# A change to a kernel

A Trainium2 kernel in Tile. Each change is traced through the code before it is run; then its result is given, and at the end why.

## The inputs

From the reference program:

~~~python
D_MODEL = 1024
BATCH = 1
SEQ = 256
DEPTH = 2
N_MEM = 256
HEAD_DIM = 64
ROPE_THETA = 500000.0
ROPE_FRACTION = 4
RMS_EPS = 1e-6
NEG_INF = -1e30
TINY = 1e-20
DSA_HEADS = 8
DSA_IDX_HEADS = 8
DSA_IDX_DIM = 32
DSA_TOPK = 256
DSA_QBLOCK = 128
MOBA_HEADS = 8
MOBA_BLOCK = 256
MOBA_TOPK = 3
MOBA_QBLOCK = 32
NSA_HEADS = 16
NSA_GROUPS = 4
NSA_CMP_LEN = 32
NSA_CMP_STRIDE = 16
NSA_SEL_LEN = 64
NSA_SEL_TOPK = 16
NSA_WINDOW = 512
NSA_QBLOCK = 32
NSA_FORCE = 1e4
MEM_HEADS = 4
MEM_HEAD_DIM = 128
D_FF = ((8 * D_MODEL + 3 * 256 - 1) // (3 * 256)) * 256
AB_SIZES = (DSA_HEADS * HEAD_DIM, HEAD_DIM, HEAD_DIM, DSA_IDX_HEADS * DSA_IDX_DIM, DSA_IDX_DIM, DSA_IDX_HEADS, MOBA_HEADS * HEAD_DIM, MOBA_HEADS * HEAD_DIM, MOBA_HEADS * HEAD_DIM)
AB_WIDTH = sum(AB_SIZES)
AB_MIX_WIDTH = (DSA_HEADS + MOBA_HEADS) * HEAD_DIM
C_SIZES = (NSA_HEADS * HEAD_DIM,) + (NSA_GROUPS * HEAD_DIM,) * 6 + (NSA_HEADS * 3,)
C_WIDTH = sum(C_SIZES)
C_MIX_WIDTH = NSA_HEADS * HEAD_DIM
~~~

The reference program's inputs, by name, type and shape:

~~~text
x: float32 [1, 256, 1024]
mem: float32 [1, 256, 1024]
positions: int32 [1, 256]
norm_mix: float32 [2, 1024]
norm_mem: float32 [2, 1024]
norm_mem_src: float32 [2, 1024]
norm_ffn: float32 [2, 1024]
ab_w_in: float32 [1, 1024, 2472]
ab_w_out: float32 [1, 1024, 1024]
dsa_q_norm: float32 [1, 64]
dsa_k_norm: float32 [1, 64]
moba_q_norm: float32 [1, 64]
moba_k_norm: float32 [1, 64]
nsa_w_in: float32 [1, 1024, 2608]
nsa_w_out: float32 [1, 1024, 1024]
nsa_q_norm: float32 [1, 64]
nsa_kcmp_norm: float32 [1, 64]
nsa_ksel_norm: float32 [1, 64]
nsa_kwin_norm: float32 [1, 64]
nsa_cmp_pos_k: float32 [1, 32, 64]
nsa_cmp_pos_v: float32 [1, 32, 64]
nsa_cmp_w1_k: float32 [1, 2048, 64]
nsa_cmp_w2_k: float32 [1, 64, 64]
nsa_cmp_w1_v: float32 [1, 2048, 64]
nsa_cmp_w2_v: float32 [1, 64, 64]
mem_w_q: float32 [2, 1024, 512]
mem_w_kv: float32 [2, 1024, 1024]
mem_w_o: float32 [2, 512, 1024]
mem_q_norm: float32 [2, 128]
mem_k_norm: float32 [2, 128]
ffn_w_in: float32 [2, 1024, 5632]
ffn_w_out: float32 [2, 2816, 1024]
~~~

## The kernel

This version passes the check below. Parts that the changes do not touch are left out, as marked.

~~~python
import math
from contextlib import ExitStack
import concourse.bass as bass
import concourse.tile as tile
from concourse import mybir
from concourse._compat import with_exitstack
F32 = mybir.dt.float32
F32R = mybir.dt.float32r
I32 = mybir.dt.int32
AF = mybir.ActivationFunctionType
OP = mybir.AluOpType
AX = mybir.AxisListType
P = 128
D = 1024
KD = D // P
SEQ = 256
NT = SEQ // P
# ... lines 18 to 25 left out
DSA_TOP = min(256, SEQ // 4)
G, HG = 4, 4
NCMP = (SEQ - 32) // 16 + 1
# ... lines 29 to 48 left out
NSLAB = 23
TAPS = 8
class Op:
# ... lines 52 to 55 left out
    def best(self):
        if self.deps is None:
            self.deps = [self.est.after(e, outs, ins) for e, outs, ins, _, _ in self.ways]
        r = []
        for d, w in zip(self.deps, self.ways):
            t = max(d, self.est.clk[w[0]], self.est.clk["port"] if self.est.locks(w[0], w[1], w[2]) else 0.0)
            r.append((t + w[3], t, w))
        return min(r, key=lambda q: q[0] + (SHY if q[2][0] == "V" else 0.0))
    def issue(self):
        e, outs, ins, cost, f = self.best()[2]
        self.est.issue(e, outs, ins, cost)
# ... lines 67 to 69 left out
class Steps:
# ... lines 71 to 73 left out
    def spawn(self, g, rank=2):
        self.n += 1
        self.new.append([rank, self.n, g, None])
    def go(self, th):
        for r in th[2]:
            th[3] = r
            if isinstance(r, Op):
                self.ops.append(th)
                return
            if not r():
                self.conds.append(th)
                return
    def run(self):
        while True:
# ... lines 88 to 102 left out
            for th in self.ops:
                _, t, w = th[3].best()
                by.setdefault(w[0], []).append((t, th))
            best = None
            for l in by.values():
                t0 = min(t for t, _ in l) + WAIT
                q = min(((th[0]() if callable(th[0]) else th[0], t, th[1], th) for t, th in l if t <= t0), key=lambda q: q[:3])
                if best is None or q[1] < best[1]:
                    best = q
            th = best[3]
            self.est.now = max(self.est.now, th[3].best()[1])
            self.ops.remove(th)
            th[3].issue()
            self.go(th)
class Est:
# ... lines 118 to 123 stand in the diff
    @staticmethod
    def span(ap):
        d = ap.ap
        lo = ap.offset % max(d[0][0], 1)
        return ap.tensor.name, lo, lo + sum(abs(s) * (n - 1) for s, n in d[1:]) + 1
    def when(self, ap, tab, e="", raw=True):
        k, lo, hi = self.span(ap)
        return max([t + HOP.get(g + e, 0.0) * (raw or e != g) for a, b, t, g in tab.get(k, ())
                    if a < hi and lo < b or raw and g == "PE" != e], default=0.0)
    def end(self, ap):
        return max([t + HOP.get(e + "PE", 0.0) for tab in (self.wr, self.rd) for _, _, t, e in tab.get(self.span(ap)[0], ())], default=0.0)
# ... lines 135 to 138 left out
    def note(self, ap, tab, t, e, over=True):
# ... lines 140 to 143 left out
        l.append((lo, hi, t, e))
    def after(self, e, outs, ins):
# ... lines 146 to 148 left out
        for a in outs:
# ... lines 150 to 152 left out
    def locks(e, outs, ins):
        if e == "V":
            big = [a for a in ins if a.shape[1:] != [1] and tuple(a.shape[1:]) != (1,)]
            return len(big) > 1 and not any(bass.MemoryType.PSUM in str(a.space) for a in (*big, *outs))
        return e == "G"
    def issue(self, e, outs, ins, cost):
        lock = self.locks(e, outs, ins)
        t = max(self.clk[e], self.after(e, outs, ins), self.clk["port"] if lock else 0.0)
        if e == "PE":
            w = int(t / 3.413)
            c = cost * (1 if self.busy.get(w - 1, 0.0) > 1.26 else 2)
            n = 1
            for d in outs[0].shape[1:]:
# ... lines 166 to 171 stand in the diff
            self.clk["port"] = t
        for a in ins:
            self.note(a, self.rd, t, e)
        for a in outs:
            self.note(a, self.wr, t, e)
    class Engine:
        def __init__(self, est, n, e):
            self.est, self.n, self.e = est, n, e
        def __getattr__(self, name):
            f = getattr(self.e, name)
            def call(*a, **k):
                aps = [v for v in (*a, *k.values()) if hasattr(v, "tensor")]
                outs, ins = [aps[0]], aps[1:]
                if name == "tensor_tensor_reduce":
                    outs.append(aps[-1])
                    ins = aps[1:-1]
                elif k.get("accum_out") is not None:
                    outs.append(k["accum_out"])
                    ins = [v for v in ins if v is not k["accum_out"]]
                def do():
                    return f(*a, **{q: v() if q in ("start", "stop") and callable(v) else v for q, v in k.items()})
                return Op(self.est, [(self.n, outs, ins, self.cost(name, a, k, outs, ins), do)])
            return call
        def cost(self, name, a, k, outs, ins):
            n = 1
            for d in (ins[0] if name in ("tensor_reduce", "max") else outs[0]).shape[1:]:
                n *= d
            if self.n == "PE":
# ... lines 200 to 208 stand in the diff
            if self.n == "V":
                two = name in ("tensor_copy", "tensor_scalar", "memset") and not any(bass.MemoryType.PSUM in str(v.space) for v in ins)
                ptr = name != "tensor_copy" and any(hasattr(v, "tensor") and len(v.shape) == 2 and v.shape[1] == 1
                                                    for v in (*a[1:], *k.values())) and n > 1
                if name == "reciprocal":
                    return 0.065 + n * 0.0064
                return 0.065 + n / (1920 if two else 960) + 0.065 * ptr
            if name == "tensor_tensor":
                thin = any(s == 0 and m > 1 for v in ins for s, m in v.ap)
                return 0.3 + 0.165 * n if k["op"] == OP.pow else 0.15 + (0.00166 if thin else 0.0021) * n
            return 0.09 + n * 0.001
class Slots:
# ... lines 221 to 227 left out
    def take(self, shape, dt=F32):
        i = min(self.open, key=self.idle)
        self.open.remove(i)
        t = self.pool.tile(shape, dt, name=f"{self.name}{i}", tag=f"{self.name}{i}", bufs=1)
        if i in self.last:
            self.est.follow(self.last[i], t)
        def free():
            self.open.append(i)
            self.last[i] = t
        return t, free
    def get(self, shape, dt=F32):
        yield self.ready
        return self.take(shape, dt)
@with_exitstack
def trunk(ctx: ExitStack, tc: tile.TileContext, I, out):
    nc = tc.nc
    est = Est(nc)
    V, S, T, PO = est.eng["V"], est.eng["S"], est.eng["PE"], est.eng["G"]
    clk = est.clk
    cp = ctx.enter_context(tc.tile_pool(name="const", bufs=1))
    wp = ctx.enter_context(tc.tile_pool(name="weights", bufs=1))
    hp = ctx.enter_context(tc.tile_pool(name="acts", bufs=1))
    tp = ctx.enter_context(tc.tile_pool(name="tmp", bufs=1))
    pp = ctx.enter_context(tc.tile_pool(name="psum", bufs=1, space=bass.MemoryType.PSUM))
# ... lines 252 to 267 left out
    spawn = ck.spawn
    MM, SP, TP, PV = Slots(est, pp, "mm", 2), Slots(est, pp, "sp", 2), Slots(est, pp, "tp", 2), Slots(est, pp, "po", 2)
    SL = Slots(est, hp, "slab", NSLAB)
    T2, T4, SN, PT = Slots(est, tp, "t2", 4), Slots(est, tp, "t4", 2), Slots(est, tp, "sn", 3), Slots(est, tp, "pt", 2)
    RP = Slots(est, tp, "rope", 3)
    GV = Slots(est, tp, "gv", 2)
# ... lines 274 to 276 left out
    def has(k, n=1):
        return lambda: flags.get(k, 0) >= n
    def tiny(n, name="tiny"):
        return tp.tile([P, n], F32, name=name, tag="tiny", bufs=96)
# ... lines 281 to 294 left out
    def plan_block(key, w, col, n, K, base=0):
        plan_at[key] = len(plan)
        for k0 in range(0, K, 2):
            plan.append((w, col, n, base + k0))
    def load(i, lag=2.0):
        if i < len(plan):
            w, col, n, k0 = plan[i]
            raw, free = RW.take([P, 2, 512])
# ... lines 303 to 307 left out
    class Unit:
        def __init__(self, i):
            n = plan[i][2]
            hl, self.free = WS.take([P, 2, 2, 512], F32R)
# ... lines 312 to 316 left out
    def pusher():
        for i in range(len(plan)):
# ... lines 319 to 321 left out
            at[0] = i
            yield move(u.hi, raw[:, :, :n])
            yield V.tensor_tensor(u.lo, raw[:, :, :n], u.hi.bitcast(F32), op=OP.subtract)
            rfree()
            units.append(u)
            load(i + RAWS)
    at = [0]
# ... lines 329 to 335 stand in the diff
    for L in range(2):
# ... lines 337 to 343 stand in the diff
        plan_block((L, "mv"), I["mem_w_kv"][L], 512, 512, KD)
        for p in range(2):
            for c in (0, 1):
                plan_block((L, "mo", p, c), I["mem_w_o"][L], 512 * c, 512, 2, 2 * p)
        for j, (c, n) in enumerate(FB):
            plan_block((L, "g", j), I["ffn_w_in"][L], c, n, KD)
            plan_block((L, "u", j), I["ffn_w_in"][L], DFF + c, n, KD)
        plan_at[L, "fo"] = len(plan)
        for k in range(0, KF - 2 * LASTC, 2):
            for c in (0, 512):
                plan.append((I["ffn_w_out"][L], c, 512, k))
        for c in (0, 512):
            for k in range(KF - 2 * LASTC, KF, 2):
                plan.append((I["ffn_w_out"][L], c, 512, k))
# ... lines 358 to 384 left out
    gps, f = TP.take([P, 512])
# ... lines 386 to 389 left out
    cm = cp.tile([P, SEQ], F32, name="cm")
    cmi = cp.tile([P, SEQ], F32, name="cmi")
    cmn = cp.tile([P, NT, NCMP], F32, name="cmn")
    sT = gT[:, 64:NG]
    kv = cp.tile([P, 7], F32, name="kv")
# ... lines 395 to 398 left out
    def tables():
# ... lines 400 to 417 left out
        yield V.tensor_tensor(ang, ang, turn, op=OP.max)
        yield V.tensor_scalar(ang, ang, -1.0, math.pi / 2, op0=OP.mult, op1=OP.add)
        yield S.activation(cos, ang, AF.Sin)
        yield has(("mix0", 0), 2)
        nsin = cp.tile([P, NT, HALF], F32, name="nsin")
        yield V.tensor_scalar(nsin, sin, -1.0, None, op0=OP.mult)
        for j, (qi, ki) in enumerate([(0, 1), (2, 3), (4, 5), (4, 6), (4, 7), (8, 10), (9, 11)]):
            yield V.tensor_mul(kv[:, j:j + 1], sT[:, qi:qi + 1], sT[:, ki:ki + 1])
        for b in (0, 64):
            yield V.memset(kv[b:b + ROT, 0:4], 1.0)
        yield V.tensor_scalar(kv[:, 0:4], kv[:, 0:4], -1.0, None, op0=OP.mult)
        gp3, f = yield from TP.get([P, 512])
        own, of = yield from SL.get([NG, 7, ROT])
# ... lines 431 to 450 left out
        yield PO.affine_select(cmn, cmn, pattern=[[P, NT], [-16, NCMP]], compare_op=OP.is_ge, fill=NEG, base=-31,
                         channel_multiplier=1)
        yield V.tensor_scalar(cmi, cm, -1.0, None, op0=OP.mult)
        done("tables")
    def pow_half(o, i):
        n = i.shape[-1]
        yield PO.tensor_tensor(o, i, mhalf[:i.shape[0], :n], op=OP.pow)
    def rope(q, H, a, b, half):
        uw, f = yield from RP.get([P, 2, H, 2, half])
        u, w = uw[:, 0], uw[:, 1]
        qv = q[:, :, :2 * half].rearrange("p h (a b) -> p h a b", a=2)
        yield tt(u, qv, a[:, None, :, :].to_broadcast([P, H, 2, half]), op=OP.mult)
        for h in range(2):
            yield tt(w[:, :, h, :], qv[:, :, 1 - h, :], b[:, None, h, :].to_broadcast([P, H, half]), op=OP.mult)
        yield tt(qv, u, w, op=OP.add)
# ... lines 466 to 470 left out
    def mm3(o, hh, hl, whi, wlo, start, stop):
        yield T.matmul(o, hh, whi, start=start, stop=False)
        yield T.matmul(o, hh, wlo, start=False, stop=False)
        yield T.matmul(o, hl, whi, start=False, stop=stop)
        done("mm")
    def gemm(key, t, h, K, ev, need=None, part=None):
        yield MM.ready
        ps, free = MM.take([P, 512])
        for k0 in range(0, K, 2):
            u = yield from unit(plan_at[key] + k0 // 2)
            if need and k0 % 4 == 0:
                yield has(need[0], need[1] + 1 + k0 // 4)
            for j in range(2):
                a, b = h(k0 + j)
                c, n = part or (0, u.n)
                yield from mm3(ps[:, :n], a, b, u.hi[:, j, c:c + n], u.lo[:, j, c:c + n], k0 + j == 0, k0 + j == K - 1)
                if j and c + n == u.n:
                    u.used()
        spawn(ev(ps[:, :n], free, t))
    def both(key, h, K, ev):
# ... lines 491 to 497 stand in the diff
        v = hp.tile([P, 1], F32, name=f"v{n}{t}")
        r = hp.tile([P, 1], F32, name=f"r{n}{t}")
        yield V.tensor_tensor(v, ss[:, 0:1], ss[:, 1:2], op=OP.add)
        yield V.tensor_scalar(v, v, 1.0 / D, EPS, op0=OP.mult, op1=OP.add)
        yield from pow_half(r, v)
        return v, r
    def evac_gain(ps, free, hi, lo, gain):
# ... lines 505 to 508 left out
        yield tt(lo, v, hi.bitcast(F32), op=OP.subtract)
        vf()
    vr = {}
    def norm(key, t, col, ver):
        gain = gT[:, col:col + KD]
        for h in range(2):
            yield has(("x", t, h), ver)
            xs = x[t][:, 512 * h:512 * h + 512]
            ps, f = yield from TP.get([P, 512])
            for k in range(4):
                yield T.transpose(ps[:, k * P:(k + 1) * P], xs[:, k * P:(k + 1) * P], ident)
# ... lines 520 to 527 stand in the diff
        return vr[key, t]
    def residual(c):
        def ev(ps, free, t):
            xs = x[t][:, 512 * c:512 * c + 512]
            yield V.tensor_tensor(xs, ps, xs, op=OP.add)
            free()
            done(("x", t, c))
        return ev
    def inv_rms(ps, H, dh, v, mul, add_k, r):
        sq, f = yield from T2.get([P, H, dh])
        yield S.activation(sq.rearrange("p h d -> p (h d)"), ps, AF.Square)
        ss = tiny(H, "hss")
        yield V.tensor_reduce(ss, sq, axis=AX.X, op=OP.add)
# ... lines 541 to 543 left out
        yield V.tensor_scalar(ss, ss, mul, e, op0=OP.mult, op1=OP.add)
# ... lines 545 to 570 left out
    def scores(t, sp, spf, items, mask, gate, sn, snf, pv, fin):
# ... lines 572 to 575 left out
        for i, (c0, r) in enumerate(items):
            mx = tiny(1, "mx")
            yield V.tensor_tensor_reduce(sn[:, i * nk:(i + 1) * nk], sp[:, c0:c0 + nk], mask[:, SEQ - nk:], r, 3e38,
                                   OP.add, OP.min, mx)
            ms.append(mx)
        spf()
        sm = tiny(n, "sm")
        for i, mx in enumerate(ms):
            e = sn[:, i * nk:(i + 1) * nk]
            yield S.activation(e, e, AF.Exp, bias=mx, scale=-1.0, accum_out=sm[:, i:i + 1])
# ... lines 586 to 604 left out
        yield V.tensor_scalar(r, s, TINY, None, op0=OP.max)
# ... lines 606 to 608 left out
    def split(ps, free, hi, lo):
        yield move(hi, ps)
        yield V.tensor_tensor(lo, ps, hi.bitcast(F32), op=OP.subtract)
        free()
    def finish(po, pof, t, half):
        hi, f1 = yield from SL.get([P, 4, P], F32R)
        lo, f2 = yield from SL.get([P, 4, P], F32R)
        yield from split(po, pof, hi, lo)
# ... lines 617 to 626 stand in the diff
        rq = {(j, t): hp.tile([P, 8], F32, name=f"rq{j}{t}") for j in range(2) for t in range(NT)}
        bias = {}
        def ev_small(ps, free, t):
            v, r = yield from root("mix0", t)
            c, cf = yield from T2.get([P, 512])
            yield S.activation(c[:, :424], ps, AF.Copy)
            sq = tp.tile([P, HD], F32, name="sqk", tag="sqk", bufs=2)
            ss = tiny(1, "ssk")
# ... lines 635 to 639 left out
            yield has("tables")
# ... lines 641 to 646 left out
            di = tp.tile([P, 4, ID], F32, name="di", tag="dk", bufs=4)
# ... lines 648 to 658 left out
            for j in range(2):
                iqT[t, j] = yield from SL.get([P, 4, P], F32R)
# ... lines 661 to 663 left out
                o = iqT[t, j][0].rearrange("p a b -> p (a b)")
                yield move(o, tps)
                yield V.tensor_tensor(o[64:], tps[64:], o[64:].bitcast(F32), op=OP.subtract)
                f()
            dqf()
            done(("iqT", t))
            k = c[:, :HD].rearrange("p (h d) -> p h d", h=1)
            yield V.tensor_scalar(k, k, rk, 8.0, op0=OP.mult, op1=OP.mult)
            yield from rope(k, 1, ra[:, t, 1], rb[:, t, 1], HALF)
# ... lines 673 to 687 stand in the diff
                        yield T.matmul(sp[:, i * SEQ:(i + 1) * SEQ], iqT[t, (h0 + i) // 4][0][:, (h0 + i) % 4, :], ikT,
                                 start=True, stop=True)
                    rl, rf = yield from SN.get([P, 2, SEQ])
                    yield S.activation(rl[:, :, :nk], sp.rearrange("p (a b) -> p a b", a=2)[:, :, :nk], AF.Relu)
                    f()
                    for i in range(2):
                        hh = h0 + i
                        s = rl[:, i, :nk]
                        if hh == 0:
                            yield V.tensor_scalar(acc[:, :nk], s, iw[:, t, 0:1], None, op0=OP.mult)
                        else:
                            yield V.scalar_tensor_tensor(acc[:, :nk], s, iw[:, t, hh:hh + 1], acc[:, :nk], op0=OP.mult, op1=OP.add)
                    rf()
                for j in range(2):
                    iqT[t, j][1]()
                yield tt(acc[:, :nk], acc[:, :nk], cmi[:, SEQ - nk:], OP.add)
                spawn(top(t, nk, acc))
        def top(t, nk, acc):
            for i in range(DSA_TOP // 8):
                m8 = tiny(8, "m8")
# ... lines 708 to 714 stand in the diff
        def ev_q(j, key):
            def ev(ps, free, t):
                q, qf = yield from T2.get([P, 8, HD])
                yield move(q.rearrange("p h d -> p (h d)"), ps)
                yield from inv_rms(ps, 8, HD, (yield from root("mix0", t))[0], 1.0, HD, rq[j, t])
# ... lines 720 to 729 stand in the diff
            return ev
        def ev_k(ps, free, t):
            q, qf = yield from T2.get([P, 8, HD])
            yield S.activation(q.rearrange("p h d -> p (h d)"), ps, AF.Copy)
            rk = tiny(8, "rk8")
            yield from inv_rms(ps, 8, HD, (yield from root("mix0", t))[0], 1.0 / HD, 1.0, rk)
            free()
            yield from rope(q, 8, ra[:, t, 3], rb[:, t, 3], HALF)
            dd, df = yield from T4.get([P, 8, 2, HD])
            yield from scale_dup(q, rk, 8, dd)
            qf()
            for i in range(2):
                if t == 0:
                    for e in range(2):
                        for jj in range(2):
                            bkT[e, 2 * i + jj] = yield from SL.get([P, 2, SEQ], F32R)
                yield lambda: (1, 2 * i + 1) in bkT
                c = slice(t * P, (t + 1) * P)
                yield from keys_T(lambda h: dd[:, 4 * i + h].rearrange("p a d -> p (a d)"), 4,
                                  [(2 * jj, 2, bkT[0, 2 * i + jj][0][:, :, c], bkT[1, 2 * i + jj][0][:, :, c])
                                   for jj in range(2)], kv[:, 1:2])
            df()
            done("bkT")
        def ev_v(ps, free, t):
            _, r = yield from root("mix0", t)
            yield move(bv[:, t], ps.rearrange("p (h d) -> p h d", h=8), r)
# ... lines 756 to 762 stand in the diff
                    yield has(("bias", t))
                else:
                    yield has(("bqT", t))
                    yield has("bkT", 2)
                    yield has("bv", 2)
                po, pof = yield from PV.get([P, 4, P])
                left = [4]
                def fin(left=left, po=po, pof=pof, t=t, br=br):
                    left[0] -= 1
                    if left[0] == 0:
                        spawn(finish(po, pof, t, br))
                for u in range(4):
                    sp, spf = yield from SP.get([P, 512])
                    sn, snf = yield from SN.get([P, 512])
# ... lines 777 to 786 stand in the diff
                        return [T.matmul(po[64 * i:64 * i + 64, u, :], av[:, b, :] if br == 0 else bv[:, b, 2 * u + i, :],
                                         pt[:, i * (t + 1) + b, :], start=(b == 0), stop=(b == t),
# ... lines 789 to 809 stand in the diff
        pos = hp.tile([32, P], F32, name="posemb")
        yield PO.memset(w2, 0.0)
        w1 = []
        for j in range(4):
            w = yield from SL.get([P, 8, HD])
            w1.append(w)
            for i, s in enumerate("kv"):
                nc.sync.dma_start(w[0][64 * i:64 * i + 64],
                                    I[f"nsa_cmp_w1_{s}"][0, 512 * j:512 * j + 512].rearrange("(t d) h -> d t h", d=HD))
        for i, s in enumerate("kv"):
            nc.sync.dma_start(w2[64 * i:64 * i + 64, 64 * i:64 * i + 64], I[f"nsa_cmp_w2_{s}"][0])
            nc.sync.dma_start(pos[:, 64 * i:64 * i + 64], I[f"nsa_cmp_pos_{s}"][0])
        w1s.update(w1=w1, w2=w2, pos=pos)
        done("cmpw")
    def mixer1():
        qrT, quT = {}, {}
# ... lines 826 to 832 stand in the diff
        def prep():
            yield has("cmpw")
            yield PO.memset(kvT[:, G, 32:], 0.0)
            ps, f = yield from TP.get([P, 512])
            yield T.transpose(ps[:, :32], w1s["pos"], ident[:32, :32])
            yield V.tensor_copy(kvT[:, G, :32], ps[:, :32])
            f()
            done("kvT")
        def ev_kc(ps, free, t):
            c, cf = yield from T2.get([P, G, 2, HD])
            yield S.activation(c, ps.rearrange("p (b g d) -> p g b d", b=2, g=G), AF.Copy, scale=(yield from root("mix1", t))[1])
            free()
            tps, f = yield from TP.get([P, 512])
            for g in range(G):
                yield T.transpose(tps[:, g * P:(g + 1) * P], c[:, g].rearrange("p a d -> p (a d)"), ident)
            yield S.activation(kvT[:, :G, t * P:(t + 1) * P], tps.rearrange("p (a b) -> p a b", a=G), AF.Copy)
            f()
            cf()
            done("kvT")
        def compress():
            yield has("kvT", 3)
            NB = (G + 1) * NCMP
            N = G * NCMP
            w1 = w1s["w1"]
            hps, hf = yield from PV.get([P, 512])
            for tt in range(32):
                if tt % TAPS == 0 and tt:
                    yield has("mm", flags["mm"] + 1)
                for i in range(2):
                    yield T.matmul(hps[64 * i:64 * i + 64, :NB], w1[tt // 8][0][64 * i:64 * i + 64, tt % 8, :],
                             kvT[64 * i:64 * i + 64, :, tt:tt + 16 * (NCMP - 1) + 1:16],
# ... lines 864 to 868 left out
            hs = tp.tile([P, N], F32, name="hs")
            yield S.activation(hs, hps[:, :N], AF.Silu, bias=pb)
# ... lines 871 to 873 left out
            kc2 = tp.tile([N, 2, HD], F32, name="kc2")
            vc = tp.tile([N, HD], F32, name="vc")
            yield V.tensor_copy(vc, cps[:N, HD:P])
            sq = tp.tile([P, HD], F32, name="sqc", tag="sqk", bufs=2)
# ... lines 878 to 887 left out
            for i in range(2):
                yield V.tensor_scalar(kbd[64 * i:64 * i + 64, :, i, :],
                                kps[64 * i:64 * i + 64, :N].rearrange("p (g n) -> p g n", g=G),
                                kv[64 * i:64 * i + 64, 4:5], None, op0=OP.mult)
            f()
            M = 8 * NCMP
            for j in range(2):
                vbig[j] = yield from SL.get([P, 8, HD])
                vb = vbig[j][0]
                sel = tp.tile([N, 2, HG, NCMP], F32, name="sel", tag="sel")
# ... lines 898 to 902 left out
                vt = tp.tile([M, HD], F32, name="vt", tag="vt")
# ... lines 904 to 911 left out
        def ev_sw(br):
            def ev(ps, free, t):
                v, r = yield from root("mix1", t)
                q, qf = yield from T2.get([P, G, HD])
                yield S.activation(q.rearrange("p h d -> p (h d)"), ps[:, :256], AF.Copy)
                rk = tiny(8, "rk8")
                yield from inv_rms(ps[:, :256], G, HD, v, 1.0 / HD, 1.0, rk[:, :G])
                if br == 0:
                    yield S.activation(vv[:, t, :G, :], ps[:, 256:].rearrange("p (h d) -> p h d", h=G), AF.Copy, scale=r)
                free()
                yield from rope(q, G, ra[:, t, 5 + br], rb[:, t, 5 + br], HALF)
                dd, df = yield from T2.get([P, G, 2, HD])
                yield from scale_dup(q, rk[:, :G], G, dd)
                qf()
                if br == 0 and t == 0:
                    for e in range(2):
                        for g in range(G):
                            kT[e, g] = yield from SL.get([P, 2, SEQ], F32R)
                yield lambda: (1, G - 1) in kT
                c = slice(t * P, (t + 1) * P)
                yield from keys_T(lambda g: dd[:, g].rearrange("p a d -> p (a d)"), G,
                                  [(g, 1, kT[0, g][0][:, br:br + 1, c], kT[1, g][0][:, br:br + 1, c]) for g in range(G)],
                                  kv[:, 2 + br:3 + br])
# ... lines 935 to 937 left out
        def ev_vw(ps, free, t):
            _, r = yield from root("mix1", t)
            yield S.activation(vv[:, t, G:, :], ps[:, :256].rearrange("p (h d) -> p h d", h=G), AF.Copy, scale=r)
# ... lines 941 to 947 left out
        def ev_q(j):
            def ev(ps, free, t):
                q, qf = yield from T2.get([P, 8, HD])
                yield move(q.rearrange("p h d -> p (h d)"), ps)
                yield from inv_rms(ps, 8, HD, (yield from root("mix1", t))[0], 1.0, HD, rq[j, t])
                free()
                quT[t, j] = yield from SL.get([P, 4, P])
                tps, f = yield from TP.get([P, 512])
                for i in range(4):
                    yield T.transpose(tps[:, i * P:(i + 1) * P], q[:, 2 * i:2 * i + 2, :].rearrange("p a d -> p (a d)"), ident)
                yield move(quT[t, j][0].rearrange("p a b -> p (a b)"), tps)
                f()
                yield from rope(q, 8, ra[:, t, 4], rb[:, t, 4], HALF)
                def dst(i):
                    qrT[t, 2 * j + i] = yield from SL.get([P, 4, P], F32R)
                    return qrT[t, 2 * j + i][0]
                yield from stack_T(q, dst)
                qf()
                done(("q", j, t))
            return ev
        def cmp_branch(t, j, put, fin):
# ... lines 969 to 999 left out
            if has(("oc", j), 2)():
                vbig[j][1]()
            fin()
        def attention():
            for j in range(2):
                for t in range(NT):
                    yield has(("q", j, t))
                    yield has("kT", 4)
                    yield has("vw", 2)
                    yield has("cmp")
# ... lines 1010 to 1013 left out
                    def fin(left=left, po=po, pof=pof, t=t, j=j):
                        left[0] -= 1
                        if left[0] == 0:
                            spawn(finish(po, pof, t, j))
# ... lines 1018 to 1023 left out
                    spawn(cmp_branch(t, j, put, fin))
                    for u in range(4):
                        g = 2 * j + u // 2
                        h0 = 8 * j + 2 * u
                        for br in range(2) if t else (None,):
# ... lines 1029 to 1031 left out
                            for i in range(2):
                                sc = sp[:, i * 256:i * 256 + 256]
                                if br is None:
                                    sc = sc.rearrange("p (a b) -> p a b", a=2)
                                for e in range(2):
                                    k = kT[e, g][0]
                                    yield T.matmul(sc, qrT[t, g][0][:, 2 * (u % 2) + i, :], k[:, :, :P] if br is None else k[:, br, :],
                                                   start=(e == 0), stop=(e == 1))
                                r = rq[j, t][:, 2 * u + i:2 * u + i + 1]
                                items += [(i * 256 + c, r) for c in ((0, P) if br is None else (0,))]
                            def gate(rc, br=br, h0=h0, t=t):
                                if br is None:
                                    return gt[t][:, h0:h0 + 2, 1:] if rc is None else rc.rearrange("p (a b) -> p a b", a=2)
                                return gt[t][:, h0:h0 + 2, 1 + br] if rc is None else rc
                            def pv(pt, put=put, br=br, g=g, u=u):
                                if br is None:
                                    return [put(i, u, vv[:, 0, G * b + g, :], pt[:, 2 * i + b, :]) for b in range(2) for i in range(2)]
                                return [put(i, u, vv[:, b, G * br + g, :], pt[:, 2 * i + b, :]) for b in range(2) for i in range(2)]
                            spawn(scores(t, sp, spf, items, cm, gate, sn, snf, pv, fin))
# ... lines 1051 to 1056 left out
        spawn(prep())
        spawn(compress())
        spawn(attention())
        for t in range(NT):
            yield from gemm((1, "kc"), t, h[t], KD, ev_kc, (("mix1", t), 0))
        yield from both((1, "ks"), h, KD, ev_sw(0))
        yield from both((1, "kw"), h, KD, ev_sw(1))
        yield from both((1, "vw"), h, KD, ev_vw)
        yield from both((1, "q0"), h, KD, ev_q(0))
        yield from both((1, "q1"), h, KD, ev_q(1))
        yield lambda: len(qrT) == 2 * G and len(quT) == 2 * NT
        spawn(mem_prep(1), 2)
    mT, mvr, mkv = {}, {}, {}
    def mem_prep(L):
        m = I["mem"][0].rearrange("(t p) d -> t p d", p=P)
        for t in range(NT):
            raw, rf = yield from T4.get([P, D])
            nc.sync.dma_start(raw, m[t])
            est.note(raw, est.wr, clk["PE"] + 6.0, "D")
# ... lines 1076 to 1082 stand in the diff
                for k in range(4):
                    yield T.transpose(ps[:, k * P:(k + 1) * P], rs[:, k * P:(k + 1) * P], ident)
                col = 32 + 8 * L + 4 * h
                yield from evac_gain(ps, f, hi[0], lo[0], gT[:, col:col + 4])
                mT[t, h] = (hi, lo)
            rf()
            mvr[t] = yield from ms_root(ss, "m", L, t)
            done(("mT", L, t))
    def msel(t):
        return lambda k: tuple(mT[t, k // 4][e][0][:, k % 4, :] for e in range(2))
    def mem_k(L):
        kT = [hp.tile([P, MH, SEQ], F32R, name=f"mkT{e}") for e in range(2)]
        mkv[L, "k"] = kT
        def ev(ps, free, t):
            q, qf = yield from T2.get([P, MH, MD])
# ... lines 1098 to 1107 left out
            yield move(hi, tv, kv[:, 5 + L:6 + L])
            yield V.scalar_tensor_tensor(lo, tv, kv[:, 5 + L:6 + L], hi.bitcast(F32), op0=OP.mult, op1=OP.subtract)
# ... lines 1110 to 1112 left out
        for t in range(NT):
            yield has(("mT", L, t))
            yield from gemm((L, "mk"), t, msel(t), KD, ev)
    def mem_attn(L):
        vm = hp.tile([P, NT, MH, MD], F32, name="mvm")
        qT, rq = {}, [hp.tile([P, MH], F32, name=f"mrq{t}") for t in range(NT)]
        def ev_q(ps, free, t):
            q, qf = yield from T2.get([P, MH, MD])
            yield S.activation(q.rearrange("p h d -> p (h d)"), ps, AF.Copy)
            yield from inv_rms(ps, MH, MD, (yield from root(("mem", L), t))[0], 1.0, MD, rq[t])
            free()
            qT[t] = (yield from SL.get([P, MH, P], F32R)), (yield from SL.get([P, MH, P], F32R))
            tps, f = yield from TP.get([P, 512])
            for i in range(MH):
                yield T.transpose(tps[:, i * P:(i + 1) * P], q[:, i, :], ident)
            hi, lo = (qT[t][e][0].rearrange("p a b -> p (a b)") for e in range(2))
            yield move(hi, tps)
            yield V.tensor_tensor(lo, tps, hi.bitcast(F32), op=OP.subtract)
            f()
            qf()
            yield has(("mk", L), 2)
            for p in range(2):
                sp, spf = yield from SP.get([P, 512])
                sn, snf = yield from SN.get([P, 512])
                for i in range(2):
                    (qh, ql), (kh, kl) = ([a[:, 2 * p + i, :] for a in b] for b in ((qT[t][0][0], qT[t][1][0]), mkv[L, "k"]))
                    yield from mm3(sp[:, i * SEQ:(i + 1) * SEQ], qh, ql, kh, kl, True, True)
                spawn(mem_pv(t, p, sp, spf, sn, snf))
            for e in range(2):
                qT[t][e][1]()
        def mem_pv(t, p, sp, spf, sn, snf):
# ... lines 1144 to 1147 left out
            for i in range(2):
                yield S.activation(sn[:, i * SEQ:(i + 1) * SEQ], sp[:, i * SEQ:(i + 1) * SEQ], AF.Exp, bias=mx[:, i:i + 1],
# ... lines 1150 to 1153 left out
            yield scale(sn, rc, 2, SEQ)
# ... lines 1155 to 1161 left out
            yield has(("mv", L, p), 2)
# ... lines 1163 to 1167 left out
            hl, hf = yield from SL.get([P, 2, 2, P], F32R)
# ... lines 1169 to 1171 left out
        def ev_v(p):
# ... lines 1173 to 1177 left out
        for t in range(NT):
            yield from gemm((L, "mq"), t, hsel(t), KD, ev_q, ((("mem", L), t), 0))
        for p in range(2):
            for t in range(NT):
                yield from gemm((L, "mv"), t, msel(t), KD, ev_v(p), part=(256 * p, 256))
        for t in range(NT):
            for h in range(2):
                for e in range(2):
                    mT[t, h][e][1]()
        for p in range(2):
            for t in range(NT):
                yield has(("mo", L, t, p))
                hl, hf = mkv[L, "o", t, p]
                for c in range(2):
# ... lines 1192 to 1198 stand in the diff
                for c in range(2):
                    yield from gemm((L, "out", half, c), t, lambda k: (hi[:, k, :], lo[:, k, :]), 4, residual(c))
                f1()
                f2()
    def ffn(L):
        aT = {}
        gs = {}
        def ev_g(ps, free, t):
            n = ps.shape[-1]
            g, gf = yield from T2.get([P, 512])
            yield S.activation(g[:, :n], ps, AF.Silu, scale=(yield from root(("ffn", L), t))[1])
            free()
            gs.setdefault(t, []).append((g, gf))
        def ev_u(c):
            def ev(ps, free, t):
                n = ps.shape[-1]
# ... lines 1215 to 1220 left out
                if t == 0:
                    for i in range(c // 256, (c + n) // 256):
                        aT[i] = ((yield from SL.get([P, 2, SEQ], F32R)), (yield from SL.get([P, 2, SEQ], F32R)))
# ... lines 1224 to 1228 left out
                for k in range(0, m, 2):
                    i = c // 256 + k // 2
                    dst.append((i, tps[:, k * P:(k + 2) * P].rearrange("p (a b) -> p a b", a=2),
# ... lines 1232 to 1240 left out
        for j, (c, n) in enumerate(FB):
            for t in range(NT):
                yield from gemm((L, "g", j), t, hsel(t), KD, ev_g, ((("ffn", L), t), 0))
            for t in range(NT):
                yield from gemm((L, "u", j), t, hsel(t), KD, ev_u(c))
        if L == 0:
            spawn(load_cmp())
        ps = {}
        for t in range(NT):
            for c in range(2):
                R = MM if t == 0 else PV
                yield R.ready
                ps[t, c] = R.take([P, 512])
# ... lines 1254 to 1262 left out
        for i in range(KF // 2 - LASTC):
            yield has(("aT", L, i), 2)
# ... lines 1265 to 1271 left out
        for t in range(NT):
            m = n
            for c in range(2):
                for i in range(KF // 2 - LASTC, KF // 2):
                    yield has(("aT", L, i), 2)
                    yield from fo((yield from unit(i0 + m)), i, c, t)
                    m += 1
                spawn(residual(c)(ps[t, c][0], ps[t, c][1], t))
        for i in range(KF // 2 - LASTC, KF // 2):
            for e in range(2):
                aT[i][e][1]()
    for t in range(NT):
        for h in range(2):
            done(("x", t, h))
    spawn(tables(), 3)
    for t in range(NT):
        spawn(norm("mix0", t, 0, 1))
    spawn(pusher(), haste)
    def main():
        ver = 1
        for L in range(2):
            yield from (mixer0 if L == 0 else mixer1)()
            yield from mem_k(L)
            ver += 2
            for t in range(NT):
                spawn(norm(("mem", L), t, 16 + 8 * L, ver))
            yield from project(L)
            ver += 2
            for t in range(NT):
                spawn(norm(("ffn", L), t, 48 + 8 * L, ver))
            yield from mem_attn(L)
            ver += 1
            if L == 0:
                for t in range(NT):
                    spawn(norm("mix1", t, 8, ver))
            yield from ffn(L)
        xo = out.rearrange("b (t p) d -> (b t) p d", p=P)
        for t in range(NT):
            for h in range(2):
                yield has(("x", t, h), ver)
                nc.sync.dma_start(xo[t][:, 512 * h:512 * h + 512], x[t][:, 512 * h:512 * h + 512])
    spawn(main(), 4)
# ... lines 1314 to 1324 left out
def kernel(**inputs):
# ... lines 1326 to 1329 left out
    for name, a in layout(inputs).items():
        arrays[f"in_{name}"] = a
        aps[name] = nc.dram_tensor(f"in_{name}", a.shape, mybir.dt.from_np(a.dtype), kind="ExternalInput").ap()
    o = nc.dram_tensor("out_x", (1, SEQ, D), F32, kind="ExternalOutput").ap()
# ... lines 1334 to 1337 left out
~~~

## The check

Each version is built for the chip and then run in the instruction-level simulator with its race detector on. The run must end, and the outputs must be finite and agree with the reference within bounds. A version can fail by a data race, a semaphore race, a deadlock, NaN or inf, wrong values, a read of memory that it has not written, or a refusal by the build. The simulator fills memory that was never written with NaN and refuses most reads of bytes that still belong to an earlier tile. Tile gives a tile its slot at its first write; tiles of one tag take their slots in the order in which the code first writes them, while other ready work may be reordered; a deadlock over slots is found when the kernel is built.

## Change 1, to the kernel above

~~~diff
--- before.py
+++ after.py
@@ -118,6 +118,7 @@
     def __init__(self, nc):
         self.clk = {"PE": 0.0, "V": 0.0, "S": 0.0, "G": 0.0, "D": 0.0, "port": 0.0}
         self.wr, self.rd, self.busy = {}, {}, {}
+        self.thin = False
         self.now = 0.0
         self.eng = {n: Est.Engine(self, n, e) for n, e in
                     (("PE", nc.tensor), ("V", nc.vector), ("S", nc.scalar), ("G", nc.gpsimd))}
@@ -166,6 +167,10 @@
                 n *= d
             self.busy[w] = self.busy.get(w, 0.0) + cost * ins[0].shape[0] / P * min(1.0, n / P)
             cost = c
+            thin = outs[0].shape[0] <= 64
+            if thin != self.thin:
+                t += 0.09
+            self.thin = thin
         t += cost
         self.clk[e] = t
         if lock:
@@ -200,9 +205,9 @@
                 if name == "transpose":
                     return max(0.03, n * (0.00042 if ins[0].dtype == F32R else 0.00084))
                 if k.get("tile_position", (0, 0))[1]:
-                    return 0.053
+                    return 0.012
                 if ins[0].dtype == F32R:
-                    return n * (1 if n >= 256 else 4) * 0.000422
+                    return n * 0.00043 + 0.009
                 return max(2 * 0.107 * ins[0].shape[-1] / P, n * 4 * 0.000422)
             if self.n == "S":
                 return (0.052 if bass.MemoryType.PSUM in str(ins[0].space) else 0.09) + n / 1200 + 0.09 * sum(hasattr(k.get(q), "tensor") for q in ("scale", "bias", "accum_out"))
@@ -329,7 +334,7 @@
     def haste():
         return 0 if at[0] < cur[0] + AHEAD else 5
     ab, cw = I["ab_w_in"][0], I["nsa_w_in"][0]
-    BL0 = [("s", 512, 424), ("aq", 0, 512), ("bk", 1448, 512), ("bq", 936, 512), ("bv", 1960, 512)]
+    BL0 = [("bk", 1448, 512), ("bq", 936, 512), ("bv", 1960, 512), ("s", 512, 424), ("aq", 0, 512)]
     BL1 = [("kc", 1024, 512), ("ks", 1536, 512), ("kw", 2048, 256), ("vw", 2304, 304), ("q0", 0, 512), ("q1", 512, 512)]
     FB = [(512 * j, min(512, DFF - 512 * j)) for j in range(6)]
     LASTC = 2
@@ -337,7 +342,7 @@
         for k, c, n in (BL0 if L == 0 else BL1):
             plan_block((L, k), ab if L == 0 else cw, c, n, KD)
         plan_block((L, "mk"), I["mem_w_kv"][L], 0, 512, KD)
-        for half in (0, 1):
+        for half in (1, 0) if L == 0 else (0, 1):
             for c in (0, 1):
                 plan_block((L, "out", half, c), (I["ab_w_out"] if L == 0 else I["nsa_w_out"])[0], 512 * c, 512, 4, 4 * half)
         plan_block((L, "mq"), I["mem_w_q"][L], 0, 512, KD)
@@ -491,7 +496,6 @@
         for t in range(NT):
             yield from gemm(key, t, h[t], K, ev)
     hT = [[cp.tile([P, KD, P], F32R, name=f"h{e}{t}") for e in range(2)] for t in range(NT)]
-    junk = tp.tile([P, 512], F32, name="junk")
     def hsel(t):
         return lambda k: (hT[t][0][:, k, :], hT[t][1][:, k, :])
     def ms_root(ss, n, L, t):
@@ -520,8 +524,10 @@
             yield from evac_gain(ps, f, hT[t][0][:, 4 * h:4 * h + 4], hT[t][1][:, 4 * h:4 * h + 4], gain[:, 4 * h:4 * h + 4])
             done((key, t))
         ss = tiny(2, "ss")
+        junk, f = yield from T2.get([P, 512])
         for h in range(2):
             yield S.activation(junk, x[t][:, 512 * h:512 * h + 512], AF.Square, accum_out=ss[:, h:h + 1])
+        f()
         vr[key, t] = yield from ms_root(ss, "h", 0, t)
     def root(key, t):
         yield lambda: (key, t) in vr
@@ -617,10 +623,10 @@
         oT[t, half] = (hi, lo, f1, f2)
         done(("oT", t, half))
     def mixer0():
-        aqT = [[SL.take([P, 4, P], F32R) for _ in range(2)] for _ in range(NT)]
-        akT, akf = SL.take([P, 2, SEQ], F32R)
-        bqT, bkT, iqT = {}, {}, {}
+        akT, akf = [], []
+        aqT, bqT, bkT, iqT = {}, {}, {}, {}
         ikT = hp.tile([P, SEQ], F32R, name="ikT")
+        rowsT = hp.tile([P, G + 1, SEQ], F32, name="kvT", tag="kvT")
         av = hp.tile([P, NT, HD], F32, name="av")
         bv = hp.tile([P, NT, 8, HD], F32, name="bv", tag="v8")
         iw = hp.tile([P, NT, IH], F32, name="iw")
@@ -673,15 +679,20 @@
             dk = tp.tile([P, 2, HD], F32, name="dk", tag="dk", bufs=4)
             yield V.tensor_copy(dk, c[:, None, :HD].to_broadcast([P, 2, HD]))
             cf()
+            if t == 0:
+                a, f = yield from SL.get([P, 2, SEQ], F32R)
+                akT.append(a)
+                akf.append(f)
+            yield lambda: akT
             yield from keys_T(lambda i: dk.rearrange("p a d -> p (a d)"), 1,
-                              [(0, 1, akT[:, 0:1, t * P:(t + 1) * P], akT[:, 1:2, t * P:(t + 1) * P])], kv[:, 0:1])
+                              [(0, 1, akT[0][:, 0:1, t * P:(t + 1) * P], akT[0][:, 1:2, t * P:(t + 1) * P])], kv[:, 0:1])
             done("akT")
         def index():
             yield has("ikT", 2)
             for t in range(NT):
                 yield has(("iqT", t))
                 nk = P * (t + 1)
-                acc = hp.tile([P, SEQ], F32, name="acc", tag="acc", bufs=2)
+                acc = rowsT[:, t, :]
                 for h0 in range(0, IH, 2):
                     sp, f = yield from SP.get([P, 512])
                     for i in range(2):
@@ -708,7 +719,7 @@
                 yield V.max(m8, acc[:, :nk])
                 yield V.match_replace(acc[:, :nk], m8, acc[:, :nk], TAKEN)
             yield V.tensor_scalar(acc[:, :nk], acc[:, :nk], -2e38, -NEG, op0=OP.is_gt, op1=OP.mult)
-            b = hp.tile([P, SEQ], F32, name=f"bias{t}")
+            b = rowsT[:, NT + t, :]
             yield tt(b[:, SEQ - nk:], acc[:, :nk], cm[:, SEQ - nk:], OP.add)
             bias[t] = b
             done(("bias", t))
@@ -720,10 +731,8 @@
                 free()
                 yield from rope(q, 8, ra[:, t, 2 * j], rb[:, t, 2 * j], HALF)
                 def dst(i):
-                    if j == 0:
-                        return aqT[t][i][0]
-                    bqT[t, i] = yield from SL.get([P, 4, P], F32R)
-                    return bqT[t, i][0]
+                    o = (bqT if j else aqT)[t, i] = yield from SL.get([P, 4, P], F32R)
+                    return o[0]
                 yield from stack_T(q, dst)
                 qf()
                 done((key, t))
@@ -756,7 +765,7 @@
             free()
             done("bv")
         def attention():
-            for br, t in ((0, 0), (0, 1), (1, 0), (1, 1)):
+            for br, t in ((1, 0), (1, 1), (0, 0), (0, 1)):
                 if br == 0:
                     yield has(("aqT", t))
                     yield has("akT", 2)
@@ -777,10 +786,10 @@
                     items = []
                     for i in range(2):
                         hh = 2 * u + i
-                        qs = (aqT[t][hh // 4] if br == 0 else bqT[t, hh // 4])[0][:, hh % 4, :]
+                        qs = (bqT if br else aqT)[t, hh // 4][0][:, hh % 4, :]
                         for e in range(2):
                             yield T.matmul(sp[:, i * SEQ:(i + 1) * SEQ], qs,
-                                     akT[:, e, :] if br == 0 else bkT[e, hh // 2][0][:, hh % 2, :],
+                                     akT[0][:, e, :] if br == 0 else bkT[e, hh // 2][0][:, hh % 2, :],
                                      start=(e == 0), stop=(e == 1))
                         items.append((i * SEQ, rq[br, t][:, hh:hh + 1]))
                     def pv(pt, po=po, t=t, br=br, u=u):
@@ -789,21 +798,22 @@
                                          tile_position=(0, 64 * i)) for b in range(t + 1) for i in range(2)]
                     spawn(scores(t, sp, spf, items, bias[t] if br == 0 else cm, None, sn, snf, pv, fin))
                 for i in range(2):
-                    (aqT[t][i] if br == 0 else bqT[t, i])[1]()
-            akf()
-            for e in range(2):
-                for i in range(4):
-                    bkT[e, i][1]()
+                    (aqT[t, i] if br == 0 else bqT[t, i])[1]()
+                if br and t:
+                    for e in range(2):
+                        for i in range(4):
+                            bkT[e, i][1]()
+            akf[0]()
         h = [hsel(t) for t in range(NT)]
         spawn(index())
         spawn(attention())
         for t in range(NT):
-            yield from gemm((0, "s"), t, h[t], KD, ev_small, (("mix0", t), 0))
+            yield from gemm((0, "bk"), t, h[t], KD, ev_k, (("mix0", t), 0))
+        yield from both((0, "bq"), h, KD, ev_q(1, "bqT"))
+        yield from both((0, "bv"), h, KD, ev_v)
+        yield from both((0, "s"), h, KD, ev_small)
+        spawn(mem_prep(0), 2)
         yield from both((0, "aq"), h, KD, ev_q(0, "aqT"))
-        yield from both((0, "bk"), h, KD, ev_k)
-        yield from both((0, "bq"), h, KD, ev_q(1, "bqT"))
-        spawn(mem_prep(0), 2)
-        yield from both((0, "bv"), h, KD, ev_v)
     w1s = {}
     def load_cmp():
         w2 = hp.tile([P, P], F32, name="w2")
@@ -826,7 +836,7 @@
         kT = {}
         vv = hp.tile([P, NT, 8, HD], F32, name="vv", tag="v8")
         gt = [hp.tile([P, G * HG, 3], F32, name=f"gt{t}") for t in range(NT)]
-        kvT = hp.tile([P, G + 1, SEQ], F32, name="kvT")
+        kvT = hp.tile([P, G + 1, SEQ], F32, name="kvT", tag="kvT")
         kbd = hp.tile([P, G, 2, NCMP], F32, name="kbd")
         rq = {(j, t): hp.tile([P, 8], F32, name=f"rq{j}{t}") for j in range(2) for t in range(NT)}
         vbig = {}
@@ -1076,7 +1086,9 @@
             ss = tiny(2, "mss")
             for h in range(2):
                 rs = raw[:, 512 * h:512 * h + 512]
+                junk, f = yield from T2.get([P, 512])
                 yield S.activation(junk, rs, AF.Square, accum_out=ss[:, h:h + 1])
+                f()
                 hi = yield from SL.get([P, 4, P], F32R)
                 lo = yield from SL.get([P, 4, P], F32R)
                 ps, f = yield from TP.get([P, 512])
@@ -1192,7 +1204,7 @@
                     yield from gemm((L, "mo", p, c), t, lambda k: (hl[:, 0, k, :], hl[:, 1, k, :]), 2, residual(c))
                 hf()
     def project(L):
-        for half in range(2):
+        for half in (1, 0) if L == 0 else (0, 1):
             for t in range(NT):
                 yield has(("oT", t, half), L + 1)
                 hi, lo, f1, f2 = oT[t, half]
~~~

### Trace

1. The hunks, in order.
- `Est.__init__`, `issue`, `cost`: a flag `thin`, 0.09 added to the modelled time, two new PE cost formulas. No buffer; they move the order in which `Steps.run` issues instructions.
- `BL0`: the weight plan of layer 0 becomes bk, bq, bv, s, aq.
- Plan of `(L, "out", half, c)`: halves 1, 0 for layer 0.
- The `junk` tile of `tp` is removed; `norm` takes a T2 slot [128, 512] and frees it.
- `mixer0`: `aqT` and `akT` come from SL on demand; new `rowsT` [128, 5, 256] fp32, tag "kvT".
- `ev_small`: `akT` taken at t == 0.
- `index`: `acc` is row t of `rowsT`; `top`: `b` is row 2 + t.
- `dst`: both branches use `SL.get`.
- `attention`: order (1,0), (1,1), (0,0), (0,1), new indexing, `bkT` freed after (1,1).
- GEMM order in `mixer0` follows `BL0`.
- `mixer1`: `kvT` gets tag "kvT".
- `mem_prep`: `junk` from T2.
- `project`: halves 1, 0 for layer 0.

2. Do plan and consumption agree? The pusher fills `units` in plan order, and `u.used()` returns WS slots. Each block of K = KD is KD/2 = 4 units: bk 0-3, bq 4-7, bv 8-11, s 12-15, aq 16-19, mk 20-23; out half 1 is at 24-27, half 0 at 28-31. `mixer0` consumes bk, bq, bv, s, aq; `project(0)` runs half 1 first. The row base `4 * half` still matches `oT[t, half]`. The orders agree.

3. Does the first GEMM still wait for `hT`? The `need` argument `(("mix0", t), 0)` moved to bk: at k0 = 0 it waits for count 1, at k0 = 4 for count 2. The later GEMMs follow in the same thread `main`, so `hT` is written before s reads it.

4. Do the evacuations that now run first read `ra`, `rb` and `kv` after they are written? In the passing order `ev_small` came first and holds the one printed wait, `yield has("tables")`. `ev_k` is printed whole: Copy, `inv_rms`, `free()`, then `rope(q, 8, ra[:, t, 3], rb[:, t, 3], HALF)`, later `keys_T(..., kv[:, 1:2])`. It has no `has("tables")`. The printed body of `rope` goes from `RP.get` straight to `tt(u, qv, a[:, None, :, :]...)`. `ev_q` also reaches `rope(q, 8, ra[:, t, 2 * j], ...)` with no such wait. The diff adds none.

5. What kept the old order safe? `ev_q(0)` was spawned only after both s GEMMs and one aq GEMM, and `ev_k` after five GEMMs. Each GEMM is 8 × 3 = 24 matmuls of 512 columns, about 24 × 0.229 = 5.5 µs in the model, doubled when `busy` is low. So `tables` had at least three GEMMs of modelled time. Now `ev_k` for t = 0 is spawned after the first GEMM.

6. Can `tables` finish by then? It stops at `yield has(("mix0", 0), 2)`, the same event that releases the second half of the first GEMM (k0 = 4, 12 matmuls, 2.7 to 5.5 µs). After that event `tables` still has `nsin`, seven `tensor_mul`, two memsets, one `tensor_scalar`, a TP slot, an SL slot `own` [NG, 7, ROT], lines 431 to 450 and the masks. It runs at rank 3, below the rank 2 of `norm` and the evacuations, and `Steps.run` prefers the lower rank within `WAIT`. On the other side, `ev_k` needs a Copy, `root("mix0", 0)` (two Squares, two V ops, a GpSimd pow) and `inv_rms` (Square, reduce, scalar op, root) before `rope`, some 3 to 5 µs of model time. The writes of `ra` and `rb` are not printed. The seven gain pairs and `nsin` point to the block after the wait, but that is not shown, nor are lines 466 to 470.

7. What follows if `rope` is issued first? Tile builds dependencies from the order of tracing. A read of `ra[:, 0, 3]` traced before its write gets no wait on that write; the later write is ordered behind the read. The read then meets bytes never written under that name. That is a read of unwritten memory, not a race. The margin is a few modelled microseconds, and the printed lines close it with nothing.

8. The shared tag "kvT". Both tiles are 5 × 256 × 4 = 5120 bytes per partition in one slot (`bufs=1`). `rowsT` is first written by `tensor_scalar(acc[:, :nk], s, iw[:, t, 0:1], ...)`, rows 0 and 1; `b` uses rows 2 and 3; row 4 is unused. For t = 0, `acc[:, :128]` is written and read, `b[:, 128:]` is written and `scores` reads `mask[:, SEQ - nk:]`, the same 128 columns. For t = 1 all 256 columns are written. `kvT` is first written in `prep` or `ev_kc`, spawned in `mixer1`, after `project(0)` has waited on every `("oT", t, half)` and hence on every `scores` that reads `bias[t]`. The slot passes cleanly.

9. `junk` in T2. The two Squares in `norm` write one slot on ScalarE and nothing reads it; Tile tracks the write-after-write. The slot is held across at most two ops with no further `get`, so a thread that holds `junk` waits for no other slot. In `mem_prep`, `f()` is called before `ps, f = yield from TP.get` rebinds the name.

10. Scores on partly written keys? Branch 1 waits on `has("bkT", 2)` and `has("bv", 2)`, branch 0 on `has("akT", 2)`, so all 256 key columns exist. `yield lambda: akT` holds t = 1 until t = 0 has appended; t = 0 never waits on t = 1.

11. SL pressure against 23 slots: `bkT` 8, `bqT` 4, `iqT` 4, `akT` 1, `aqT` 4, `mT` 8, `finish` 8, `own` 1. Branch 1 needs only bk, bq, bv and then frees 12. `mem_prep(0)` starts after s, and `iqT` frees after `index`. Lasting holders are `mT` 8, `oT` half 1 with 4, `aqT` 4 and `akT` 1, which is 17, leaving room for the two `finish` calls of branch 0 (`aqT[0, *]` frees first). `project` frees half 1 before waiting on half 0. No stall appears. The chained assignment in `dst` stores the pair and returns `o[0]`.

12. PSUM use and operands are unchanged in shape; SBUF only shrinks (`junk`, `acc`, `bias` gone).

13. Weighing. Slots, tags, plan order and frees close on printed lines. Some accesses do not, the first being the `rope` reads of `ra` and `rb` in `ev_k` (and `kv[:, 1:2]` after them): they now come one GEMM into the kernel with no wait on "tables", while `tables` is gated on the same norm event and ranks lower. This depends on the modelled schedule, so it is likely and not certain. If it happens it is met first, as a read of memory never written. The forecast is that failure, with a pass the next most probable result.

Verdict before the run: it reads memory that it has not written, or goes out of bounds (chance of passing: 40 in 100).

### Result

The version read memory that it had not written, or went out of bounds.

~~~text
RuntimeError: Attempt to read data for sbuf tensor ra_107 (id: 22) accessed memory that's uninitialized
~~~

## Trying a fix

Steps 4 to 7 of the trace found this: the uninitialized sbuf tensor `ra_107` is the `ra` that `rope` reads in `ev_k`, now traced ahead of its write. `ev_k` and `ev_q` need `has("tables")`, placed before `T2.get` so that no T2 slot is held.

~~~diff
--- before.py
+++ after.py
@@ -726,4 +726,5 @@
         def ev_q(j, key):
             def ev(ps, free, t):
+                yield has("tables")
                 q, qf = yield from T2.get([P, 8, HD])
                 yield move(q.rearrange("p h d -> p (h d)"), ps)
@@ -739,4 +740,5 @@
             return ev
         def ev_k(ps, free, t):
+            yield has("tables")
             q, qf = yield from T2.get([P, 8, HD])
             yield S.activation(q.rearrange("p h d -> p (h d)"), ps, AF.Copy)
~~~

The flag comes at the end of `tables`, so every read of `ra`, `rb`, `kv` and `cm` by branch 1 is traced after its write. While waiting, an evacuation holds only one of the 2 MM slots; `main` may pause, but the printed part of `tables` needs TP and SL and one norm event. The remaining risks are left-out lines of `tables` that need `main`, and a hidden stall over the 23 SL slots. Both look small. Chance of passing: 83 in 100.

The patched version passed the check.

The run confirms that the two waits remove the failure; neither wait was tested alone, and it was not run on a chip. They cure the fault but add more order than needed: the printed lines of the Copy and `inv_rms` read no table, so a wait after `free()`, before `rope`, should suffice for the tables. Lines 541 to 543 of `inv_rms` and the lines of `move` are left out, and that placement would hold a T2 slot during the wait. The message names `ra` but not its reader; that `ev_k` read it first is inferred from the order of the GEMMs. "every read of `ra`" being traced after its write is likely, since that write is left out. With both MM slots held, `main` cannot start its third GEMM before `tables` ends; that overlap is given up.

## Why change 1 failed

Instructions are traced in the order in which `Steps.run` issues them, and between threads that order is fixed only by when a thread is spawned and by what it waits for: a flag such as `has("tables")`, another condition, or a free slot. Before the change the same `rope` reads had no printed guard either: among the printed lines, only the modelled schedule protected them.

A chip would be harmed: the Trainium skill, Trainium Architecture — The Big Picture, states that engines synchronize only through semaphores, and Tile makes no wait that holds this read for a write traced later. It orders that write behind the read, so the rotation would use whatever bytes `ra` held before (not run).

The trace in hindsight. Step 4 decided it, and step 7 named the kind correctly. In step 5, "at least three GEMMs of modelled time" holds for `tables` as a whole; its part after the gate has less, since the gate can open as late as k0 = 4 of the first GEMM, which leaves 12 + 24 + 24 = 60 matmuls, 2.5 GEMMs. Step 5 is false at "24 matmuls of 512 columns, about 24 × 0.229 = 5.5 µs" for the old order: the two s GEMMs are 424 columns wide, and 0.229 comes from the new cost formula, where the old one gives 512 × 0.000422 = 0.216 and 424 × 0.000422 = 0.179. Step 6 guessed where `ra` is written and the "3 to 5 µs"; both rest on left-out lines. The result settles that the read came first. The patched version keeps the tag, T2 and SL edits, consistent with steps 8, 9 and 11.

To carry over. When a change can alter the order of issue in a kernel whose trace order comes from a modelled scheduler, check that every read of a tile written by another thread is held behind the write that it needs, by a wait, its own or one earlier in a chain of waits, or by its thread being spawned after that write. A thread that used to run later may have had only the modelled times to protect it.
